# A change to a kernel

A Trainium2 kernel in raw Bass. Each change is traced through the code before it is run; then its result is given, and at the end why.

## The inputs

From the reference program:

~~~python
D_MODEL = 1024
BATCH = 1
SEQ = 256
DEPTH = 2
N_BRANCH = 4
MIX_W = 256
SGU_GROUPS = 4
SGU_CHUNK = 128
N_Q_HEADS = 4
N_KV_HEADS = 2
HEAD_DIM = 64
WINDOW = 128
ROT_DIM = HEAD_DIM // 4
ROPE_THETA = 500000.0
SHORT_CONV = 3
CONFORMER_CONV = 31
N_GROUPS = 4
EXPERTS_PER_GROUP = 4
N_EXPERTS = N_GROUPS * EXPERTS_PER_GROUP
TOP_K = 2
D_EXPERT = 256
EPS = 1e-6
IN_WIDTHS = (MIX_W, MIX_W,
             N_Q_HEADS * HEAD_DIM, N_KV_HEADS * HEAD_DIM, N_KV_HEADS * HEAD_DIM,
             MIX_W, MIX_W, MIX_W,
             MIX_W, MIX_W)
D_IN = sum(IN_WIDTHS)
kernel_name = 'hybrid_gated_branches_hier_moe'
_drawn_inputs = setup_inputs
def setup_inputs(seed: int = 0) -> dict:
    key = jax.random.key(seed)
    ks = jax.random.split(key, 32)
    L = DEPTH
    f32 = jnp.float32
    def nrm(k, shape, scale):
        return jax.random.normal(k, shape, dtype=f32) * scale
    def gain(k, shape):
        return 1.0 + nrm(k, shape, 0.02)
    return {
        'x': nrm(ks[0], (BATCH, SEQ, D_MODEL), 1.0),
        'positions': jnp.broadcast_to(jnp.arange(SEQ, dtype=jnp.int32)[None], (BATCH, SEQ)),
        'norm1_g': gain(ks[1], (L, D_MODEL)),
        'w_in': nrm(ks[2], (L, D_MODEL, D_IN), D_MODEL ** -0.5),
        'sgu_ln_g': gain(ks[3], (L, MIX_W)),
        'sgu_ln_b': nrm(ks[4], (L, MIX_W), 0.02),
        'sgu_w': nrm(ks[5], (L, SGU_GROUPS, SGU_CHUNK, SGU_CHUNK), SGU_CHUNK ** -0.5),
        'sgu_b': gain(ks[6], (L, SGU_GROUPS, SGU_CHUNK)),
        'q_norm_g': gain(ks[7], (L, HEAD_DIM)),
        'k_norm_g': gain(ks[8], (L, HEAD_DIM)),
        'sinks': nrm(ks[9], (L, N_Q_HEADS), 0.5),
        'conv3_w': nrm(ks[10], (L, SHORT_CONV, MIX_W), SHORT_CONV ** -0.5),
        'conv31_w': nrm(ks[11], (L, CONFORMER_CONV, MIX_W), CONFORMER_CONV ** -0.5),
        'conv31_b': nrm(ks[12], (L, MIX_W), 0.02),
        'cnorm_g': gain(ks[13], (L, MIX_W)),
        'cnorm_b': nrm(ks[14], (L, MIX_W), 0.02),
        'w_branch': nrm(ks[15], (L, N_BRANCH, MIX_W, D_MODEL), MIX_W ** -0.5),
        'w_gate': nrm(ks[16], (L, D_MODEL, N_BRANCH * D_MODEL), D_MODEL ** -0.5),
        'b_gate': nrm(ks[17], (L, N_BRANCH * D_MODEL), 0.02),
        'w_o': nrm(ks[18], (L, D_MODEL, D_MODEL), D_MODEL ** -0.5),
        'norm2_g': gain(ks[19], (L, D_MODEL)),
        'w_group': nrm(ks[20], (L, D_MODEL, N_GROUPS), D_MODEL ** -0.5),
        'b_group': nrm(ks[21], (L, N_GROUPS), 0.01),
        'w_expert': nrm(ks[22], (L, D_MODEL, N_EXPERTS), D_MODEL ** -0.5),
        'b_expert': nrm(ks[23], (L, N_EXPERTS), 0.01),
        'w_e_gate': nrm(ks[24], (L, N_EXPERTS, D_MODEL, D_EXPERT), D_MODEL ** -0.5),
        'w_e_up': nrm(ks[25], (L, N_EXPERTS, D_MODEL, D_EXPERT), D_MODEL ** -0.5),
        'w_e_down': nrm(ks[26], (L, N_EXPERTS, D_EXPERT, D_MODEL), D_EXPERT ** -0.5),
    }
def setup_inputs(seed=0):
    import zlib
    import numpy as np
    out = dict(_drawn_inputs(seed))
    spreads = {}
    factors = {'sgu_ln_g': 20.708,
     'sgu_ln_b': 13.836,
     'q_norm_g': 4.017,
     'k_norm_g': 6.623,
     'sinks': 69.518,
     'cnorm_g': 12.097,
     'cnorm_b': 12.986,
     'b_gate': 3.25,
     'b_group': 90.123,
     'b_expert': 20.924,
     'sgu_b': 5.951,
     'norm2_g': 3.518}
    for name, (base, spread) in spreads.items():
        noise = np.random.default_rng([zlib.crc32(name.encode()), seed]).standard_normal(out[name].shape)
        drawn = base * np.exp(spread * noise) if base else spread * noise
        out[name] = __import__('jax').numpy.asarray(drawn.astype(out[name].dtype))
    for name, factor in factors.items():
        out[name] = (out[name] * factor).astype(out[name].dtype)
    return out
~~~

## The kernel

This version passes the check below. Parts that the changes do not touch are left out, as marked.

~~~python
from contextlib import ExitStack
import numpy as np
import concourse.bass as bass
from concourse import mybir
F32 = mybir.dt.float32
F32R = mybir.dt.float32r
I32 = mybir.dt.int32
ALU = mybir.AluOpType
ACT = mybir.ActivationFunctionType
AX = mybir.AxisListType.X
P = 128
EPS = 1e-6
ROPE_THETA = 500000.0
NEG = -1.0e30
RAW = 4
PART = 4
UNIT = 2048
DMAS = 2
def trunk(nc, x_in, positions, norm1_g, w_in, sgu_ln_g, sgu_ln_b, sgu_w, sgu_b, q_norm_g, k_norm_g, sinks,
          conv3_w, conv31_w, conv31_b, cnorm_g, cnorm_b, w_branch, w_gate, b_gate, w_o,
          norm2_g, w_group, b_group, w_expert, b_expert, w_e_gate, w_e_up, w_e_down, out):
    DEPTH, D, D_IN = w_in.shape
    SEQ = x_in.shape[1]
    T = SEQ // P
    KT = D // P
    NBR, MIX = w_branch.shape[1], w_branch.shape[2]
    CT = MIX // P
    GS = sgu_w.shape[1]
    HD = q_norm_g.shape[1]
    NQ = sinks.shape[1]
    NKV = (D_IN - 7 * MIX - NQ * HD) // (2 * HD)
    NH = NQ + NKV
    ROT = HD // 4
    HALF = ROT // 2
    K3, K31 = conv3_w.shape[1], conv31_w.shape[1]
    NG = w_group.shape[2]
    NE = w_expert.shape[2]
    EPG = NE // NG
    F = w_e_gate.shape[3]
    FT = F // P
    NR = NG + NE
    assert (T, KT, CT, GS, NQ, NG, EPG, FT) == (2, 8, 2, 4, 4, 4, 4, 2) and SEQ == 256
    units_a = [("in", b, h) for b in range(4) for h in range(2)] + [("in_last", 4, h) for h in range(2)]
    GB = [0, 2, 4, 6, 1, 3, 5, 7]
# ... lines 45 to 50 left out
    NA, NM = len(units_a), len(units_m)
    assert all(n % r == 0 for n in (NA, NM) for r in (RAW, PART))
    G0, O0 = 10, 32
    GQ = [n for n, u in enumerate(units_a) if u[0] == "gate_q"]
    YU = [n for n, u in enumerate(units_a) if u[0] == "branch"]
    AHEAD = PART - 1
    def width(n, moe):
        kind = "gu" if moe else units_a[n][0]
        return UNIT // 2 if kind in ("in_last", "gate_q") else UNIT
    class At:
        def __init__(self, l, passes, moe):
            self.l, self.passes, self.moe = l, passes, moe
        def unit(self, n):
            return (self.l + 1) * NA + self.passes * NM + n if self.moe else self.l * NA + self.passes * NM + n
        def ring(self, n):
            return self.unit(n) + 1
        def slot(self, n, ring):
            return n % ring
        def landed(self, n):
            layers = self.l + 1 if self.moe else self.l
            return 16 * DMAS * (layers * (NA // RAW) + self.passes * (NM // RAW) + n // RAW + 1)
    with ExitStack() as ctx:
        def sb(name, shape, dt=F32):
            return ctx.enter_context(nc.sbuf_tensor(name, shape, dt))
        def sem(name):
            return ctx.enter_context(nc.semaphore(name))
# ... lines 77 to 105 left out
        NROW = K31 + 3 + K3
        rows = sb("rows", [NROW, MIX])
        BR = NBR * KT
# ... lines 109 to 113 left out
        ones = sb("ones", [P, P])
# ... lines 115 to 122 left out
        mhalf = sb("mhalf", [P, 16])
        warm = sb("warm", [1, 1])
        posi = sb("posi", [P, T], I32)
        cos_sin = sb("cos_sin", [P, 2, T, HALF])
        ssq = sb("ssq", [P, T])
        ssqh = sb("ssqh", [P, T, 2])
        ms1 = sb("ms1", [P, T])
        rs1 = sb("rs1", [P, T])
# ... lines 131 to 139 left out
        def take(n):
            at_small[0] += n
            return small[:, at_small[0] - n:at_small[0]]
        r1 = take(24 * T).rearrange("p (i t) -> p i t", t=T)
        r4 = take(12 * T * NG).rearrange("p (i t g) -> p i t g", t=T, g=NG)
# ... lines 145 to 152 left out
        tab = sb("tab", [P, 3, 8], I32)
        h_hi = a_hi[:, :].rearrange("p (k s) -> p k s", k=KT)
        h_lo = a_lo[:, :].rearrange("p (k s) -> p k s", k=KT)
        xt_hi = a_hi[:, :].rearrange("p (t k s) -> p t k s", t=T, k=KT)
# ... lines 157 to 186 left out
        Y_BANKS = ((4, 5), (6, 7), (4, 5), (6, 7), (1, 2), (3, 0), (4, 5), (6, 7))
        Y_AFTER = {2: 0, 3: 1, 6: 2, 7: 3}
        O_BANKS = ((1, 2), (3, 0))
        bank = [ctx.enter_context(nc.psum_tensor(f"bank{i}", [P, 512], F32)) for i in range(8)]
        landed = [sem(f"landed{i}") for i in range(RAW)]
        hi_done = sem("hi_done")
        split_done = sem("split_done")
        unit_used = sem("unit_used")
        x_loaded, pos_loaded = [sem(f"x_loaded{t}") for t in range(T)], sem("pos_loaded")
        par_g = sem("par_g")
        par_a, par_r = sem("par_a"), sem("par_r")
        pool_consts = sem("pool_consts")
        stored = sem("stored")
        dve_step = sem("dve_step")
        names = {}
        def S(name):
            if name not in names:
                names[name] = sem(name)
            return names[name]
        DVE_STEPS = 164
        class Steps:
            def __init__(self, eng, s):
                self.eng, self.s, self.n = eng, s, 0
                self.base = 0
            def at(self, base):
                self.base, self.n = base, 0
            def do(self, ins):
                ins.then_inc(self.s, 1)
                self.n += 1
                self.eng.wait_ge(self.s, self.base + self.n)
            def mark(self, ins):
                ins.then_inc(self.s, 1)
                self.n += 1
                return self.n
            def upto(self, n):
                self.eng.wait_ge(self.s, self.base + n)
        block = ctx.enter_context(nc.Block())
        @block.sync
        def _(sp):
            for t in range(T):
                sp.dma_start(x[:, t, :], x_in[0, P * t:P * t + P, :]).then_inc(x_loaded[t], 16)
            sp.dma_start(posi[:, :], positions[0].rearrange("(t p) -> p t", p=P),
                         allow_slow_non_contiguous=True).then_inc(pos_loaded, 16)
            def norm_gains(l):
                sp.dma_start(g1[:, :], norm1_g[l].rearrange("(p c) -> p c", c=KT)).then_inc(par_g, 16)
            def mixer_parameters(l):
                sp.dma_start(lng[:, :], row(sgu_ln_g, l)).then_inc(par_a, 16)
                sp.dma_start(lnb[:, :], row(sgu_ln_b, l)).then_inc(par_a, 16)
                sp.dma_start(sgw[:, :, :], sgu_w[l].rearrange("g t s -> t g s")).then_inc(par_a, 16)
                sp.dma_start(sgb[:, :], sgu_b[l]).then_inc(par_a, 16)
                sp.dma_start(qg[:, :], row(q_norm_g, l)).then_inc(par_a, 16)
                sp.dma_start(kg[:, :], row(k_norm_g, l)).then_inc(par_a, 16)
                sp.dma_start(snk[:, :], row(sinks, l)).then_inc(par_a, 16)
                r = 0
                for w, k in ((conv31_w, K31), (conv31_b, 1), (cnorm_g, 1), (cnorm_b, 1), (conv3_w, K3)):
                    src = w[l] if k > 1 else w[l].unsqueeze(0)
                    sp.dma_start(rows[r:r + k, :], src).then_inc(par_a, 16)
                    r += k
                sp.dma_start(brow[:, :], b_gate[l].rearrange("(r p) -> r p", p=P)).then_inc(par_a, 16)
            def row(w, l):
                return w[l].unsqueeze(0).to_broadcast([P, w.shape[1]])
            def router_parameters(l):
                sp.dma_start(wr[:, :, 0:NG], w_group[l].rearrange("(p c) e -> p c e", c=KT)).then_inc(par_r, 16)
                sp.dma_start(wr[:, :, NG:NR], w_expert[l].rearrange("(p c) e -> p c e", c=KT)).then_inc(par_r, 16)
                sp.dma_start(rb[0:NG, :], b_group[l].unsqueeze(1)).then_inc(par_r, 16)
                sp.dma_start(rb[NG:NR, :], b_expert[l].unsqueeze(1)).then_inc(par_r, 16)
                sp.dma_start(g2[:, :], norm2_g[l].rearrange("(p c) -> p c", c=KT)).then_inc(par_r, 16)
            def load(at, n, kind, i, h, l, e=None, table=False):
                slot = at.slot(n, RAW)
                sp.wait_ge(split_done, at.ring(n))
                if table:
                    sp.wait_ge(S("tab_ready"), l + 1)
                dst = raw[:, slot, :]
                for j in range(DMAS):
                    if kind == "in":
                        d = dst.rearrange("p (c m) -> p c m", c=4)[:, 2 * j:2 * j + 2, :]
                        s = w_in[l].rearrange("(p c) m -> p c m", c=KT)[:, 4 * h + 2 * j:4 * h + 2 * j + 2,
                                                                       512 * i:512 * i + 512]
                    elif kind == "in_last":
                        d = dst[:, 0:1024].rearrange("p (c m) -> p c m", c=4)[:, 2 * j:2 * j + 2, :]
                        s = w_in[l].rearrange("(p c) m -> p c m", c=KT)[:, 4 * h + 2 * j:4 * h + 2 * j + 2,
                                                                       512 * i:512 * i + 256]
                    elif kind == "gate":
                        d = dst.rearrange("p (c m) -> p c m", c=4)[:, 2 * j:2 * j + 2, :]
                        s = w_gate[l].rearrange("(p c) m -> p c m", c=KT)[:, 4 * h + 2 * j:4 * h + 2 * j + 2,
                                                                         512 * i:512 * i + 512]
                    elif kind == "gate_q":
                        d = dst[:, 512 * j:512 * j + 512]
                        s = w_gate[l].rearrange("(p c) m -> p c m", c=KT)[:, 2 * h + j, 512 * i:512 * i + 512]
                    elif kind == "branch":
                        d = dst.rearrange("p (r m) -> p r m", m=256)[:, 4 * j:4 * j + 4, :]
                        s = w_branch[l].rearrange("n (c p) m -> p (n c) m", p=P)[:, 4 * j:4 * j + 4, 256 * i:256 * i + 256]
                    elif kind == "out":
                        d = dst[:, 1024 * j:1024 * j + 1024]
                        s = w_o[l, P * (i + j):P * (i + j + 1), :]
                    elif kind == "gu":
                        d = dst[:, 1024 * j:1024 * j + 1024].rearrange("p (c f) -> p c f", c=4)
                        w = (w_e_gate, w_e_up)[j]
                        s = w[l, e].rearrange("(p c) f -> p c f", c=KT)[:, 4 * h:4 * h + 4, :]
                    else:
                        d = dst[:, 1024 * j:1024 * j + 1024]
                        s = w_e_down[l, e, P * j:P * j + P, :]
                    sp.dma_start(d, s).then_inc(landed[slot], 16)
            def first_units(at, l):
                for n in range(AHEAD):
                    load(at, n, *units_a[n], l)
            norm_gains(0)
            first_units(At(0, 0, False), 0)
            mixer_parameters(0)
            router_parameters(0)
            sp.wait_ge(S("tab_zero"), 1)
            for l in range(DEPTH):
                before = sp.value_load(tab[0:1, 0, 7:8], min_val=0, max_val=DEPTH * (NG + 1)) if l else 0
                at = At(l, before, False)
                for n in range(AHEAD, NA):
                    load(at, n, *units_a[n], l)
                with sp.Fori(0, NG - 1) as g:
                    at = At(l, before + g, True)
                    for n, (kind, i, h) in enumerate(units_m):
                        load(at, n, kind, i, h, l, g * EPG + i, table=n == NM - 1)
                npass = sp.value_load(tab[0:1, 0, 6:7], min_val=NG, max_val=NG + 1)
                with sp.Fori(NG - 1, npass) as p:
                    g = sp.value_load(tab[0:1, 0, bass.ds(p, 1)], min_val=0, max_val=NG - 1)
                    at = At(l, before + p, True)
                    for n, (kind, i, h) in enumerate(units_m):
                        load(at, n, kind, i, h, l, g * EPG + i)
                nxt = (l + 1) % DEPTH
                first_units(At(l + 1, before + npass, False), nxt)
                if l < DEPTH - 1:
                    sp.wait_ge(S("x_mid"), 4 * (l + 1))
# ... lines 317 to 328 left out
        def _(pool):
            k = [0]
            def step(ins):
                ins.then_inc(pool_consts, 1)
                k[0] += 1
                pool.wait_ge(pool_consts, k[0])
            g = nc.gpsimd
            step(g.memset(ones[:, :], 1.0))
            step(g.memset(ident[:, :], 0.0))
            step(g.affine_select(out=ident[:, :], in_=ident[:, :], compare_op=ALU.not_equal, fill=1.0, base=0,
                                 pattern=[[-1, P]], channel_multiplier=1))
            step(g.memset(mhalf[:, :], -0.5))
            def power(ready, dst, src, width, done, l):
                pool.wait_ge(S(ready), l + 1)
                g.tensor_tensor(dst, src, mhalf[:, 0:width], ALU.pow).then_inc(S(done), 1)
            def power1(l):
                for t in range(T):
                    pool.wait_ge(S("n1_ms"), T * l + t + 1)
                    g.tensor_tensor(rs1[:, t:t + 1], ms1[:, t:t + 1], mhalf[:, 0:1], ALU.pow).then_inc(S("n1_rs"), 1)
            power1(0)
            step(g.affine_select(out=below[:, :], in_=ones[:, :], compare_op=ALU.is_ge, fill=0.0, base=-1,
                                 pattern=[[1, P]], channel_multiplier=-1))
            step(g.affine_select(out=upto[:, :], in_=ones[:, :], compare_op=ALU.is_ge, fill=0.0, base=0,
                                 pattern=[[1, P]], channel_multiplier=-1))
            step(g.memset(amask[:, :], 0.0))
            step(g.affine_select(out=amask[:, 0:P], in_=amask[:, 0:P], compare_op=ALU.is_ge, fill=NEG, base=-1,
                                 pattern=[[1, P]], channel_multiplier=-1))
            step(g.affine_select(out=amask[:, P:2 * P], in_=amask[:, P:2 * P], compare_op=ALU.is_ge, fill=NEG, base=0,
                                 pattern=[[-1, P]], channel_multiplier=1))
            step(g.iota(iota[:, :], pattern=[[1, 512]], base=0, channel_multiplier=0,
                        allow_small_or_imprecise_dtypes=True))
            step(g.iota(icol[:, :], pattern=[[P, NG]], base=0, channel_multiplier=1,
                        allow_small_or_imprecise_dtypes=True))
            step(g.iota(widx[:, 0, :], pattern=[[-1, NG]], base=NG, channel_multiplier=0,
                        allow_small_or_imprecise_dtypes=True))
            step(g.iota(widx[:, 1, :], pattern=[[1, NG]], base=0, channel_multiplier=0,
                        allow_small_or_imprecise_dtypes=True))
            step(g.iota(widx[:, 2, :], pattern=[[1, NG]], base=1, channel_multiplier=0,
                        allow_small_or_imprecise_dtypes=True))
            step(g.memset(widx[:, 2, NG - 1:NG], 0.0))
            step(g.memset(sgsel[:, :], 1.0))
            w = MIX // GS
            step(g.affine_select(out=sgsel[:, :], in_=sgsel[:, :], compare_op=ALU.is_ge, fill=0.0, base=0,
                                 pattern=[[1, MIX]], channel_multiplier=-w))
            step(g.affine_select(out=sgsel[:, :], in_=sgsel[:, :], compare_op=ALU.is_ge, fill=0.0, base=w - 1,
                                 pattern=[[-1, MIX]], channel_multiplier=w))
            for l in range(DEPTH):
                power("v_ms", v_rs[:, :], v_ss[:, :], T, "v_rs_done", l)
                power("qk_ms", qkrs[:, :], qkss[:, :], T * NH, "qk_rs", l)
                power("n2_ms", rstd[:, :], ssq[:, :], T, "n2_rs", l)
                if l < DEPTH - 1:
                    power1(l + 1)
            pool.drain()
        @block.scalar
        def _(act):
            a = nc.scalar
            def hi(at, n):
                slot = at.slot(n, RAW)
                act.wait_ge(landed[slot], at.landed(n))
                act.wait_ge(unit_used, at.ring(n))
                w = width(n, at.moe)
                a.activation(w_hi[:, at.slot(n, PART), 0:w], raw[:, slot, 0:w], ACT.Copy).then_inc(hi_done, 1)
            def used(at, n):
                act.wait_ge(unit_used, at.unit(n) + PART + 1)
            def pass_tokens(half, slot):
                a.activation(g_hi[:, 4 * half:4 * half + 4, :], xg[:, 4 * half:4 * half + 4, bass.ds(slot, P)],
                             ACT.Copy).then_inc(S("gp_hi"), 1)
            def scale_rows(l, n, t):
                act.wait_ge(S(n + "_rs"), l + 1)
                a.activation(xn[:, t, :, :], x[:, t, :].rearrange("q (p c) -> q c p", c=KT), ACT.Identity,
                             scale=rstd[:, t:t + 1]).then_inc(S(n + "_xa"), 1)
            def square(t, h):
                a.activation(xnf[:, D * t + 512 * h:D * t + 512 * h + 512], x[:, t, 512 * h:512 * h + 512], ACT.Square,
                             accum_out=ssqh[:, t, h:h + 1]).then_inc(S("n1_ssq"), 1)
            act.wait_ge(S("ssq_zero"), 1)
            for t in range(T):
                act.wait_ge(x_loaded[t], 16)
                a.activation(xnf[:, D * t:D * t + D], x[:, t, :], ACT.Square,
                             accum_out=ssqh[:, t, 0:1]).then_inc(S("n1_ssq"), 2)
            hi(At(0, 0, False), 0)
            act.wait_ge(S("tab_zero"), 1)
            for l in range(DEPTH):
                act.wait_ge(par_g, 16 * (l + 1))
                for k in range(KT):
                    act.wait_ge(S("n1_t"), 4 * l + k % 4 + 1)
                    if k >= 4:
                        act.wait_ge(S("h_lo_done"), KT * l + k - 3)
                    a.activation(h_hi[:, k, :], bank[4 + k % 4][:, 256 * (k // 4):256 * (k // 4) + 256], ACT.Identity,
                                 scale=g1[:, k:k + 1]).then_inc(S("h_hi_done"), 1)
                before = act.value_load(tab[0:1, 0, 7:8], min_val=0, max_val=DEPTH * (NG + 1)) if l else 0
                at = At(l, before, False)
                if l == 0:
                    hi(at, 1)
                    hi(at, 2)
                    act.wait_ge(S("angles"), 1)
                    a.activation(cos_sin[:, :, :, :], rope[:, 0, 0:2, 0:2, :], ACT.Sin).then_inc(S("rope_ready"), 1)
                for n in range(AHEAD, 6):
                    hi(at, n)
                used(at, 1)
# ... lines 428 to 450 left out
                def gate(i):
                    h, n = i // NBR, i % NBR
                    used(at, GQ[3] if i == 7 else G0 + 2 * i + 1)
                    if i == 0:
                        act.wait_ge(S("cols_done"), l + 1)
                    for f in range(4):
                        if i == 6 and f == 0:
                            act.wait_ge(S("o_done"), l + 1)
                        k = 4 * h + f
                        a.activation(gates[:, h, n, f, :], bank[(2 * i + f // 2 + 1) % 4][:, 256 * (f % 2):256 * (f % 2) + 256],
                                     ACT.Sigmoid, bias=bgc[:, KT * n + k:KT * n + k + 1]).then_inc(S("gates_done"), 1)
# ... lines 462 to 482 left out
                gate(3)
                for i, b in enumerate((7, 4, 5)):
                    act.wait_ge(S("p_tp"), 3 * l + i + 1)
                    a.activation(p_t[:, 4 * i:4 * i + 4, :].rearrange("p a s -> p (a s)"), bank[b][:, :],
# ... lines 487 to 497 left out
                a.activation(d_sig[:, :, :].rearrange("p c s -> p (c s)"), d_acc[:, :, :].rearrange("p c s -> p (c s)"),
                             ACT.Square).then_inc(S("dsq_done"), 1)
                hi(at, 24)
                act.wait_ge(S("dv_done"), l + 1)
# ... lines 502 to 513 left out
                def merged_hi(k):
                    used(at, GQ[k // 2])
                    act.wait_ge(S("m_sum"), KT * l + k + 1)
                    a.activation(h_hi[:, k, :], prod[:, k % 2, 2, :], ACT.Copy).then_inc(S("m_hi_done"), 1)
                hi(at, 27)
                gate(6)
# ... lines 520 to 573 left out
                with act.Fori(0, npass) as p:
                    tile = act.value_load(tab[0:1, 1, bass.ds(p + 1, 1)], min_val=0, max_val=NG - 1)
                    PP = before + p
                    at = At(l, PP, True)
                    def silu(e):
                        act.wait_ge(unit_used, at.unit((1, 3, 6, 9)[e]) + PART + 1)
                        a.activation(sil[:, e % 2, :], bank[6 + e % 2][:, 0:F], ACT.Silu).then_inc(S("sil_done"), 1)
                    def hidden(e):
                        act.wait_ge(S("hid_tp"), EPG * PP + e + 1)
                        a.activation(hd_hi[:, e % 2, :, :].rearrange("p f s -> p (f s)"), bank[6 + e % 2][:, 0:F],
                                     ACT.Copy).then_inc(S("hd_hi_done"), 1)
                    a.activation(warm[:, 0:1], ones[0:1, 0:1], ACT.Silu)
                    hi(at, 3)
                    hi(at, 4)
# ... lines 588 to 602 left out
                    pass_tokens(1, tile * P)
                    ahead = At(l, PP + 1, True)
                    hi(ahead, 0)
                    hidden(3)
# ... lines 607 to 618 left out
        def _(dve):
            v = nc.vector
            step = Steps(dve, dve_step)
            def lo(at, n):
                slot, part = at.slot(n, RAW), at.slot(n, PART)
                dve.wait_ge(hi_done, at.unit(n) + 1)
                w = width(n, at.moe)
                v.tensor_tensor(w_lo[:, part, 0:w], raw[:, slot, 0:w], w_hi[:, part, 0:w].bitcast(F32),
                                ALU.subtract).then_inc(split_done, 1)
            def pass_low(passes, half, slot):
                dve.wait_ge(S("gp_hi"), 2 * passes + half + 1)
                k = slice(4 * half, 4 * half + 4)
                v.tensor_tensor(g_lo[:, k, :], xg[:, k, bass.ds(slot, P)], g_hi[:, k, :].bitcast(F32),
                                ALU.subtract).then_inc(S("gp_lo"), 1)
            def bc(ap, shape, axis):
                return ap.unsqueeze(axis).to_broadcast(shape)
            v.memset(ssqh[:, :, :], 0.0).then_inc(S("ssq_zero"), 1)
            v.memset(dpad[:, :, 0:K31 - 1], 0.0).then_inc(split_done, RAW)
            v.memset(bx[:, 0, 0:K3 - 1], 0.0).then_inc(unit_used, PART)
            v.memset(bx[:, 1, 0:K3 - 1], 0.0)
            v.memset(zero[:, :].bitcast(F32), 0.0).then_inc(S("zero_done"), 1)
            step.do(v.memset(tab_f[:, :, :], 0.0))
            v.tensor_copy(tab[:, :, :], tab_f[:, :, :]).then_inc(S("tab_zero"), 1)
            def rstd_input(l, n):
                dve.wait_ge(S(n + "_ssq"), T * (l + 1))
                v.tensor_scalar(ssq[:, :], ssq[:, :], 1.0 / D, EPS, ALU.mult, ALU.add).then_inc(S(n + "_ms"), 1)
            def scale_rows(l, n, t):
                dve.wait_ge(S(n + "_rs"), l + 1)
                v.tensor_scalar(xn[:, t, :, :], x[:, t, :].rearrange("q (p c) -> q c p", c=KT), rstd[:, t:t + 1], None,
                                ALU.mult).then_inc(S(n + "_xd"), 1)
            def rstd_rows(l):
                for t in range(T):
                    dve.wait_ge(S("n1_ssq"), 2 * T * l + 2 * t + 2)
                    v.tensor_scalar(ms1[:, t:t + 1], ssqh[:, t, 0:1], ssqh[:, t, 1:2], float(D * EPS), ALU.add,
                                    ALU.add).then_inc(S("n1_ms"), 1)
                for t in range(T):
                    dve.wait_ge(S("n1_rs"), T * l + t + 1)
                    v.tensor_scalar(xn[:, t, :, :], x[:, t, :].rearrange("q (p c) -> q c p", c=KT), rs1[:, t:t + 1],
                                    float(D ** 0.5), ALU.mult, ALU.mult).then_inc(S("n1_x"), 1)
            rstd_rows(0)
            lo(At(0, 0, False), 0)
            def rope_angles():
                dve.wait_ge(pos_loaded, 16)
                ang = rope[:, 0, 0:2, 0:2, :]
                cyc = rope[:, 1, 0:2, 0:2, :]
                posf = v_mu
                step.do(v.tensor_copy(posf[:, :], posi[:, :]))
                inv = [float(np.float32(ROPE_THETA ** (-2.0 * j / ROT))) for j in range(HALF)]
                for j in range(HALF):
                    step.do(v.tensor_scalar(ang[:, 1, :, j], posf[:, :], inv[j], None, ALU.mult))
                step.do(v.tensor_scalar(cyc[:, 1], ang[:, 1], float(np.float32(1 / (2 * np.pi))), None, ALU.mult))
                step.do(v.tensor_scalar(cyc[:, 0], cyc[:, 1], 0.25, None, ALU.add))
                big = float(1.5 * 2 ** 23)
                step.do(v.tensor_scalar(cyc, cyc, big, None, ALU.add))
                step.do(v.tensor_scalar(cyc, cyc, big, None, ALU.subtract))
                step.do(v.tensor_copy(ang[:, 0], ang[:, 1]))
                c1 = 6.28125
                c2 = float(np.float32(np.floor((2 * np.pi - c1) * 2 ** 20) / 2 ** 20))
                c3 = float(np.float32(2 * np.pi - c1 - c2))
                for c in (c1, c2, c3):
                    step.do(v.scalar_tensor_tensor(out=ang, in0=cyc, scalar=-c, in1=ang, op0=ALU.mult, op1=ALU.add))
                step.do(v.tensor_scalar(ang[:, 0], ang[:, 0], float(np.float32(np.pi / 2)), None, ALU.add))
                pi = float(np.float32(3.1415925))
                v.tensor_scalar(ang, ang, pi, -pi, ALU.min, ALU.max).then_inc(S("angles"), 1)
            def first_tables():
                dve.wait_ge(pool_consts, 18)
                for i in range(3):
                    step.do(v.tensor_copy(tab_f[:, i, 0:NG], widx[:, 1, :]))
            for l in range(DEPTH):
                for k in range(KT):
                    dve.wait_ge(S("h_hi_done"), KT * l + k + 1)
                    v.scalar_tensor_tensor(out=h_lo[:, k, :], in0=bank[4 + k % 4][:, 256 * (k // 4):256 * (k // 4) + 256],
                                           scalar=g1[:, k:k + 1], in1=h_hi[:, k, :].bitcast(F32),
                                           op0=ALU.mult, op1=ALU.subtract).then_inc(S("h_lo_done"), 1)
                before = dve.value_load(tab[0:1, 0, 7:8], min_val=0, max_val=DEPTH * (NG + 1)) if l else 0
                at = At(l, before, False)
                if l == 0:
                    lo(at, 1)
                    lo(at, 2)
                    rope_angles()
                    first_tables()
                    n_first = step.n
                step.at(n_first + DVE_STEPS * l)
                lo(at, 3)
                lo(at, 4)
                lo(at, 5)
                dve.wait_ge(S("sgw_tp"), l + 1)
                v.tensor_tensor(sgw_t[:, :, :], bank[4][:, :].rearrange("p (g t) -> p g t", g=GS),
                                bc(upto[:, :], [P, GS, P], 1), ALU.mult).then_inc(S("sgw_done"), 1)
                dve.wait_ge(S("cols_tp"), l + 1)
                v.tensor_copy(pcols[:, :], bank[5][:, 0:CT * NROW + BR]).then_inc(S("cols_done"), 1)
                dve.wait_ge(S("win_act"), 7 * l + 2)
                step.do(v.tensor_scalar(v_mu[:, :], v_mu[:, :], -1.0 / MIX, None, ALU.mult))
# ... lines 712 to 747 left out
                cs, sn = (bc(cos_sin[:, i, :, :], [P, T, NH, HALF], 2) for i in range(2))
                for i, (aa, bb) in enumerate(((x1, cs), (x2, sn), (x2, cs), (x1, sn))):
                    step.do(v.tensor_tensor(rope[:, i], aa, bb, ALU.mult))
                step.do(v.tensor_tensor(x1, rope[:, 0], rope[:, 1], ALU.subtract))
                v.tensor_tensor(x2, rope[:, 2], rope[:, 3], ALU.add).then_inc(S("qk_done"), 1)
                lo(at, 11)
                used = lambda n: dve.wait_ge(unit_used, at.unit(n) + PART + 1)
                used(7)
                dve.wait_ge(S("win_act"), 7 * l + 6)
# ... lines 757 to 855 left out
                def merged_low(k):
                    dve.wait_ge(S("m_hi_done"), KT * l + k + 1)
                    v.tensor_tensor(h_lo[:, k, :], prod[:, k % 2, 2, :], h_hi[:, k, :].bitcast(F32),
                                    ALU.subtract).then_inc(S("m_lo_done"), 1)
# ... lines 860 to 933 left out
                def first_max(dst, val, m, i):
                    step.do(v.tensor_reduce(m, val, AX, ALU.max))
                    step.do(v.tensor_tensor(dst, val, b4(m), ALU.is_equal))
                    step.do(v.tensor_tensor(dst, dst, wi(0), ALU.mult))
                    step.do(v.tensor_reduce(r1[:, i, :], dst, AX, ALU.max))
                    step.do(v.tensor_tensor(dst, dst, b4(r1[:, i, :]), ALU.is_equal))
# ... lines 940 to 1014 left out
                with dve.Fori(0, npass) as p:
# ... lines 1016 to 1018 left out
                    PP = before + p
                    at = At(l, PP, True)
                    cwf2 = cwt.rearrange("p q e -> p (q e)")
                    def hidden(e):
                        dve.wait_ge(S("sil_done"), EPG * PP + e + 1)
                        v.scalar_tensor_tensor(out=hid[:, e % 2, :], in0=sil[:, e % 2, :],
                                               scalar=cwf2[:, bass.ds(cw * EPG + e, 1)], in1=bank[6 + e % 2][:, F:2 * F],
                                               op0=ALU.mult, op1=ALU.mult).then_inc(S("hid_done"), 1)
                    def hidden_lo(e):
                        dve.wait_ge(S("hd_hi_done"), EPG * PP + e + 1)
                        v.tensor_tensor(hd_lo[:, e % 2, :, :].rearrange("p f s -> p (f s)"), bank[6 + e % 2][:, 0:F],
                                        hd_hi[:, e % 2, :, :].rearrange("p f s -> p (f s)").bitcast(F32),
                                        ALU.subtract).then_inc(S("hd_lo_done"), 1)
# ... lines 1032 to 1049 left out
                    hidden_lo(3)
                    ahead = At(l, PP + 1, True)
                    lo(ahead, 0)
                    lo(ahead, 1)
# ... lines 1054 to 1071 left out
        def _(pe):
            mm = nc.tensor.matmul
            tp = nc.tensor.transpose
            def ready(at, n):
                pe.wait_ge(split_done, at.unit(n) + RAW + 1)
            def three(ps, a2, b2, first, last, shared=False):
                mm(ps, a2[0], b2[0], start=first, stop=False, skip_group_check=shared)
                mm(ps, a2[1], b2[0], start=False, stop=False, skip_group_check=shared)
                return mm(ps, a2[0], b2[1], start=False, stop=last, skip_group_check=shared)
            def parts(at, n, shape, **kw):
                s = at.slot(n, PART)
                return [w[:, s, :].rearrange(shape, **kw) for w in (w_hi, w_lo)]
            def both(pair, *ix):
                return [w[(slice(None),) + ix] for w in pair]
            def keep_warm(b, n):
                for _ in range(n):
                    mm(bank[b][:, 0:P], ones[:, :], ones[:, :], start=True, stop=True)
            H = [h_hi, h_lo]
            pe.wait_ge(pool_consts, 3)
            pe.wait_ge(S("zero_done"), 1)
            pe.wait_ge(S("tab_zero"), 1)
            for l in range(DEPTH):
                keep_warm(4, 16 if l else 14)
                for t in range(T):
                    pe.wait_ge(S("n1_x"), T * l + t + 1)
                    for k in (0, 4, 1, 5, 2, 6, 3, 7):
                        c = 256 * (k // 4) + P * t
                        last = tp(bank[4 + k % 4][:, c:c + P], xn[:, t, k, :], ident[:, :])
                        if t == T - 1 and k >= 4:
                            last.then_inc(S("n1_t"), 1)
                before = pe.value_load(tab[0:1, 0, 7:8], min_val=0, max_val=DEPTH * (NG + 1)) if l else 0
                at = At(l, before, False)
                def parameter_columns():
                    if l == 0:
                        pe.wait_ge(pool_consts, 18)
                    pe.wait_ge(par_a, 16 * 13 * (l + 1))
                    for g in range(GS):
                        last = tp(bank[4][:, P * g:P * g + P], sgw[:, g, :], ident[:, :])
                    last.then_inc(S("sgw_tp"), 1)
                    for c in range(CT):
                        last = tp(bank[5][:, NROW * c:NROW * c + NROW], rows[:, P * c:P * c + P], ident[0:NROW, 0:NROW])
                    last = tp(bank[5][:, CT * NROW:CT * NROW + BR], brow[:, :], ident[0:BR, 0:BR])
                    last.then_inc(S("cols_tp"), 1)
                def tokens(job, b2, k, t, first, last, col=0, n=512, shared=False):
                    return three(bank[job][:, col:col + n], both(H, k, slice(P * t, P * t + P)), b2, first, last, shared)
                def channels(job, wp, k, kk, f, first, last):
                    fb = f % 2
                    return three(bank[job][:, 256 * fb:256 * fb + 256], both(wp, kk, slice(P * f, P * f + P)),
                                 both(H, k), first and fb == 0, last, True)
                for b in range(4):
                    for h in range(2):
                        n = 2 * b + h
                        if h == 0 and b >= 2:
                            pe.wait_ge(S("win_act"), 7 * l + 2 * (b - 1))
                        if n == 2:
                            parameter_columns()
                        ready(at, n)
                        wp = parts(at, n, "p (c m) -> p c m", c=4)
                        for kk in range(4):
                            k = 4 * h + kk
                            fi, la = k == 0, k == KT - 1
                            if b == 0:
                                pe.wait_ge(S("h_lo_done"), KT * l + k + 1)
                                for f in range(2):
                                    channels(0, wp, k, kk, f, fi, la)
                                for t in range(T):
                                    last = tokens(1, both(wp, kk, slice(256, 512)), k, t, fi and t == 0, la,
                                                  256 * t, 256, True)
                            elif b == 1:
                                for t in range(T):
                                    last = tokens(2 + t, both(wp, kk), k, t, fi, la)
                            else:
                                for f in range(4):
                                    last = channels(2 * (b % 2) + f // 2, wp, k, kk, f, fi, la)
                        last.then_inc(unit_used, 1)
                pe.wait_ge(S("win_act"), 7 * l + 5)
                for h in range(2):
                    ready(at, 8 + h)
                    wp = [w[:, 0:4, :] for w in parts(at, 8 + h, "p (c m) -> p c m", c=8)]
                    for kk in range(4):
                        for f in range(2):
                            last = channels(0, wp, 4 * h + kk, kk, f, h == 0 and kk == 0, 4 * h + kk == KT - 1)
                    last.then_inc(unit_used, 1)
                def gate_free(b, i):
                    if b == 0 and i == 0:
                        pe.wait_ge(S("win_act"), 7 * l + 6)
                    elif b == 0:
                        pe.wait_ge(S("win_dve"), 2 * l + 1)
                    elif b == 1 and i == 0:
                        pe.wait_ge(S("win_dve"), 2 * l + 2)
                    elif b == 1:
                        pe.wait_ge(S("win_act"), 7 * l + 7)
                    else:
                        pe.wait_ge(S("gates_done"), 32 * l + 4 * (b - 2) + 2 * i + 2)
                def gate_unit(b, n, k0, tiles):
                    ready(at, n)
                    wp = parts(at, n, "p (c m) -> p c m", c=4)
                    for kk in range(tiles):
                        k = k0 + kk
                        for f in range(4):
                            if k == 0 and f % 2 == 0:
                                gate_free(b, f // 2)
                            last = channels((2 * b + f // 2 + 1) % 4, wp, k, kk, f, k == 0, k == KT - 1)
                    last.then_inc(unit_used, 1)
                def gate_block(b):
                    for h in range(2):
                        gate_unit(b, G0 + 2 * b + h, 4 * h, 4)
# ... lines 1179 to 1187 left out
                def score(ps, h, tq, tk):
                    r = slice(HD * (h // 2), HD * (h // 2) + HD)
                    return mm(ps, qk_t[r, tq, P * (h % 2):P * (h % 2) + P], qk_t[r, tk, 2 * P:3 * P], start=True, stop=True)
                pe.wait_ge(S("sgw_done"), l + 1)
                pe.wait_ge(S("cols_done"), l + 1)
# ... lines 1193 to 1205 left out
                for c in range(CT):
                    for t in range(T):
                        o = slice(SEQ * c + P * t, SEQ * c + P * t + P)
                        mm(bank[7][:, o], sgsel[:, P * c:P * c + P], sgb[:, :], start=True, stop=False,
                           skip_group_check=True)
                        for j in range(2):
                            g = 2 * c + j
                            last = mm(bank[7][64 * j:64 * j + 64, o], v_n[:, t, 64 * g:64 * g + 64], sgw_t[:, g, :],
                                      start=False, stop=True, skip_group_check=True)
                last.then_inc(S("z_done"), 1)
                gate_block(2)
# ... lines 1217 to 1230 left out
                for c in range(CT):
                    last = mm(bank[4][:, 0:SEQ], ones[:, :], d_acc[:, c, :], start=c == 0, stop=c == CT - 1)
                last.then_inc(S("dsum_done"), 1)
                for h in range(NQ):
                    kv, r = h // 2, slice(64 * (h % 2), 64 * (h % 2) + 64)
                    vv = lambda t: qkv[:, t, (NH + kv) * HD:(NH + kv + 1) * HD]
                    o = SEQ * (h // 2)
                    mm(bank[6][r, o:o + P], vv(0), p_t[:, h, :], start=True, stop=True)
                    mm(bank[6][r, o + P:o + 2 * P], vv(0), p_t[:, 4 + 2 * h, :], start=True, stop=False)
                    last = mm(bank[6][r, o + P:o + 2 * P], vv(1), p_t[:, 5 + 2 * h, :], start=False, stop=True)
                last.then_inc(S("o_done"), 1)
                gate_unit(5, G0 + 10, 0, 4)
# ... lines 1243 to 1247 left out
                Y = [y_hi, y_lo]
                def branch_slice(k):
# ... lines 1250 to 1262 left out
                    for n in range(NBR):
# ... lines 1264 to 1267 left out
                        if n == 1:
                            last.then_inc(S("y_a"), 1)
                    last.then_inc(unit_used if k % 2 else S("y_b"), 1)
                gate_unit(6, G0 + 12, 0, 4)
                branch_slice(0)
# ... lines 1273 to 1280 left out
                def project(k, t, h):
                    wp = parts(at, O0 + k // 2, "p (c m) -> p c m", c=2)
                    return three(bank[O_BANKS[t][h]][:, :], both(H, k, slice(P * t, P * t + P)),
                                 both(wp, k % 2, slice(512 * h, 512 * h + 512)), k == 0, k == KT - 1)
                def project_half(t, k):
                    if t == 0:
                        pe.wait_ge(S("m_lo_done"), KT * l + k + 1)
                        ready(at, O0 + k // 2)
                    for h in range(2):
                        last = project(k, t, h)
                    return last
# ... lines 1292 to 1295 left out
                for k in range(4):
                    last = project_half(1, k)
                    if k % 2:
                        last.then_inc(unit_used, 1)
                for k in range(6, KT):
                    last = project_half(0, k)
                last.then_inc(S("o_half"), 1)
                for h in range(2):
                    for k in range(4, KT):
                        last = project(k, 1, h)
                        if h == 1 and k % 2:
                            last.then_inc(unit_used, 1)
                    if h == 0:
                        last.then_inc(S("o_part"), 1)
# ... lines 1310 to 1331 left out
                mm(bank[2][:, 2 * NG:3 * NG], ones[:, :], r4[:, 3, 0, :], start=True, stop=False)
                mm(bank[2][:, 2 * NG:3 * NG], ones[:, :], r4[:, 3, 1, :], start=False, stop=True).then_inc(S("rank_done"), 1)
                pe.wait_ge(S("sel_done"), T * (l + 1))
                pe.wait_ge(S("xt_lo_done"), T * (l + 1))
# ... lines 1336 to 1357 left out
                last.then_inc(S("cw_done"), 1)
                def scatter(final=False):
                    for i in range(4):
                        t, h = i // 2, i % 2
                        if final and i == 2:
                            last.then_inc(S("scat_half"), 1)
                        for zz in (z_hi, z_lo):
                            last = mm(bank[i][:, :], sel_t[:, P * t:P * t + P], zz[:, 512 * h:512 * h + 512],
                                      start=False, stop=zz is z_lo, skip_group_check=True)
                    last.then_inc(S("scattered"), 1)
                npass = pe.value_load(tab[0:1, 0, 6:7], min_val=NG, max_val=NG + 1)
                with pe.Fori(0, npass) as p:
                    PP = before + p
                    at = At(l, PP, True)
                    G = [g_hi, g_lo]
                    HD_ = [hd_hi, hd_lo]
                    def gate_up(e, h, n):
                        if e == 0:
                            pe.wait_ge(S("gp_lo"), 2 * (PP + l) + h + 1)
                        ready(at, n)
                        wp = parts(at, n, "p (w c f) -> p w c f", w=2, c=4)
                        for c in range(4):
                            k = 4 * h + c
                            last = three(bank[6 + e % 2][:, :].rearrange("p (w f) -> p w f", w=2), both(G, k),
                                         [w[:, :, c, :] for w in wp], k == 0, k == KT - 1)
                        last.then_inc(unit_used, 1)
                    def hidden_tp(e):
                        pe.wait_ge(S("hid_done"), EPG * PP + e + 1)
                        for f in range(FT):
                            last = tp(bank[6 + e % 2][:, P * f:P * f + P], hid[:, e % 2, P * f:P * f + P], ident[:, :])
                        last.then_inc(S("hid_tp"), 1)
                    def down(e, n):
                        ready(at, n)
                        pe.wait_ge(S("hd_lo_done"), EPG * PP + e + 1)
                        wp = parts(at, n, "p (c m) -> p c m", c=FT)
                        for h in range(2):
                            if e == EPG - 1 and h == 1:
                                last.then_inc(S("y_bank"), 1)
                            for f in range(FT):
                                last = three(bank[4 + h][:, :], both(HD_, e % 2, f), both(wp, f, slice(512 * h, 512 * h + 512)),
                                             e == 0 and f == 0, e == EPG - 1 and f == FT - 1)
                        last.then_inc(unit_used, 1)
                    gate_up(0, 0, 0)
                    gate_up(0, 1, 1)
# ... lines 1402 to 1419 left out
_INS = ['x', 'positions', 'norm1_g', 'w_in', 'sgu_ln_g', 'sgu_ln_b', 'sgu_w', 'sgu_b', 'q_norm_g', 'k_norm_g', 'sinks',
        'conv3_w', 'conv31_w', 'conv31_b', 'cnorm_g', 'cnorm_b', 'w_branch', 'w_gate', 'b_gate', 'w_o',
        'norm2_g', 'w_group', 'b_group', 'w_expert', 'b_expert', 'w_e_gate', 'w_e_up', 'w_e_down']
def kernel(**inputs):
# ... lines 1424 to 1427 left out
    for name in _INS:
        a = np.ascontiguousarray(inputs[name])
        arrays[f"in_{name}"] = a
        args.append(nc.dram_tensor(f"in_{name}", a.shape, mybir.dt.from_np(a.dtype), kind="ExternalInput").ap())
    args.append(nc.dram_tensor("out_x", inputs["x"].shape, F32, kind="ExternalOutput").ap())
# ... lines 1433 to 1436 left out
~~~

## The check

Each version is built for the chip and then run in the instruction-level simulator with its race detector on. The run must end, and the outputs must be finite and agree with the reference within bounds. A version can fail by a data race, a semaphore race, a deadlock, NaN or inf, wrong values, a read of memory that it has not written, or a refusal by the build. The simulator fills memory that was never written with NaN and refuses most reads of bytes that still belong to an earlier tile. The race detector takes semaphore waits and drains, with what follows from them, as order. Queue order serves between TensorE's matmuls and transposes, except in the row-tile case below; on another engine it does not order a compute instruction's write after an earlier compute instruction's read, whatever the distance. It also counts as data races, when nothing orders them, two engines on one PSUM bank and 32-partition quadrant, reads included; two matmuls from different row tiles of one tiling mode into one bank and quadrant; and two Pool instructions in which different Q7 cores both read or both write the same 16 partitions, the cores being counted from each operand's start partition. A wait on an engine's compute instruction covers its earlier compute instructions. Most reads of SBUF or PSUM bytes last written under another tensor's name are refused, padding included.

## Change 1, to the kernel above

~~~diff
--- before.py
+++ after.py
@@ -225,8 +225,6 @@
         def _(sp):
             for t in range(T):
                 sp.dma_start(x[:, t, :], x_in[0, P * t:P * t + P, :]).then_inc(x_loaded[t], 16)
-            sp.dma_start(posi[:, :], positions[0].rearrange("(t p) -> p t", p=P),
-                         allow_slow_non_contiguous=True).then_inc(pos_loaded, 16)
             def norm_gains(l):
                 sp.dma_start(g1[:, :], norm1_g[l].rearrange("(p c) -> p c", c=KT)).then_inc(par_g, 16)
             def mixer_parameters(l):
@@ -287,11 +285,14 @@
                         d = dst[:, 1024 * j:1024 * j + 1024]
                         s = w_e_down[l, e, P * j:P * j + P, :]
                     sp.dma_start(d, s).then_inc(landed[slot], 16)
-            def first_units(at, l):
-                for n in range(AHEAD):
+            def first_units(at, l, n0=0):
+                for n in range(n0, AHEAD):
                     load(at, n, *units_a[n], l)
+            load(At(0, 0, False), 0, *units_a[0], 0)
             norm_gains(0)
-            first_units(At(0, 0, False), 0)
+            first_units(At(0, 0, False), 0, 1)
+            sp.dma_start(posi[:, :], positions[0].rearrange("(t p) -> p t", p=P),
+                         allow_slow_non_contiguous=True).then_inc(pos_loaded, 16)
             mixer_parameters(0)
             router_parameters(0)
             sp.wait_ge(S("tab_zero"), 1)
@@ -400,6 +401,8 @@
             def square(t, h):
                 a.activation(xnf[:, D * t + 512 * h:D * t + 512 * h + 512], x[:, t, 512 * h:512 * h + 512], ACT.Square,
                              accum_out=ssqh[:, t, h:h + 1]).then_inc(S("n1_ssq"), 1)
+            act.wait_ge(pool_consts, 1)
+            a.activation(warm[:, 0:1], ones[0:1, 0:1], ACT.Square)
             act.wait_ge(S("ssq_zero"), 1)
             for t in range(T):
                 act.wait_ge(x_loaded[t], 16)
@@ -656,7 +659,6 @@
                     v.tensor_scalar(xn[:, t, :, :], x[:, t, :].rearrange("q (p c) -> q c p", c=KT), rs1[:, t:t + 1],
                                     float(D ** 0.5), ALU.mult, ALU.mult).then_inc(S("n1_x"), 1)
             rstd_rows(0)
-            lo(At(0, 0, False), 0)
             def rope_angles():
                 dve.wait_ge(pos_loaded, 16)
                 ang = rope[:, 0, 0:2, 0:2, :]
@@ -690,6 +692,8 @@
                     v.scalar_tensor_tensor(out=h_lo[:, k, :], in0=bank[4 + k % 4][:, 256 * (k // 4):256 * (k // 4) + 256],
                                            scalar=g1[:, k:k + 1], in1=h_hi[:, k, :].bitcast(F32),
                                            op0=ALU.mult, op1=ALU.subtract).then_inc(S("h_lo_done"), 1)
+                    if l == 0 and k == 3:
+                        lo(At(0, 0, False), 0)
                 before = dve.value_load(tab[0:1, 0, 7:8], min_val=0, max_val=DEPTH * (NG + 1)) if l else 0
                 at = At(l, before, False)
                 if l == 0:
@@ -1099,6 +1103,8 @@
                         last = tp(bank[4 + k % 4][:, c:c + P], xn[:, t, k, :], ident[:, :])
                         if t == T - 1 and k >= 4:
                             last.then_inc(S("n1_t"), 1)
+                if l == 0:
+                    keep_warm(3, 6)
                 before = pe.value_load(tab[0:1, 0, 7:8], min_val=0, max_val=DEPTH * (NG + 1)) if l else 0
                 at = At(l, before, False)
                 def parameter_columns():
@@ -1118,6 +1124,27 @@
                     fb = f % 2
                     return three(bank[job][:, 256 * fb:256 * fb + 256], both(wp, kk, slice(P * f, P * f + P)),
                                  both(H, k), first and fb == 0, last, True)
+                def first_products(at, n, h, wp):
+                    ks = [4 * h + kk for kk in range(4)]
+                    pe.wait_ge(hi_done, at.unit(n) + 1)
+                    for kk, k in enumerate(ks):
+                        pe.wait_ge(S("h_lo_done"), KT * l + k + 1)
+                        for hp in H:
+                            for f in range(2):
+                                mm(bank[0][:, 256 * f:256 * f + 256], wp[0][:, kk, P * f:P * f + P], hp[:, k, :],
+                                   start=k == 0 and f == 0 and hp is h_hi, stop=False, skip_group_check=True)
+                            for t in range(T):
+                                mm(bank[1][:, 256 * t:256 * t + 256], hp[:, k, P * t:P * t + P], wp[0][:, kk, 256:512],
+                                   start=k == 0 and t == 0 and hp is h_hi, stop=False, skip_group_check=True)
+                    ready(at, n)
+                    for kk, k in enumerate(ks):
+                        for f in range(2):
+                            mm(bank[0][:, 256 * f:256 * f + 256], wp[1][:, kk, P * f:P * f + P], h_hi[:, k, :],
+                               start=False, stop=k == KT - 1, skip_group_check=True)
+                        for t in range(T):
+                            last = mm(bank[1][:, 256 * t:256 * t + 256], h_hi[:, k, P * t:P * t + P], wp[1][:, kk, 256:512],
+                                      start=False, stop=k == KT - 1, skip_group_check=True)
+                    return last
                 for b in range(4):
                     for h in range(2):
                         n = 2 * b + h
@@ -1125,8 +1152,11 @@
                             pe.wait_ge(S("win_act"), 7 * l + 2 * (b - 1))
                         if n == 2:
                             parameter_columns()
+                        wp = parts(at, n, "p (c m) -> p c m", c=4)
+                        if l == 0 and b == 0:
+                            first_products(at, n, h, wp).then_inc(unit_used, 1)
+                            continue
                         ready(at, n)
-                        wp = parts(at, n, "p (c m) -> p c m", c=4)
                         for kk in range(4):
                             k = 4 * h + kk
                             fi, la = k == 0, k == KT - 1
~~~

### Trace

1. The hunks, in order.
- H1: the `posi` DMA (`pos_loaded`) leaves its early place on SP.
- H2: unit 0 is loaded before `norm_gains(0)`; units 1 and 2 follow through `n0=1`; the `posi` DMA comes after them. Touches `raw`, `landed`, `split_done`, `par_g`.
- H3: ScalarE waits `pool_consts >= 1`, then reads `ones[0:1, 0:1]` and writes `warm`.
- H4: `lo(At(0, 0, False), 0)` is removed after `rstd_rows(0)` on VectorE.
- H5: the same `lo` is placed after `h_lo` step k = 3 of layer 0. Touches `w_lo`, `hi_done`, `split_done`.
- H6: `keep_warm(3, 6)` in layer 0, writing `bank[3][:, 0:128]`.
- H7: `first_products`, matmuls into banks 0 and 1, waits on `hi_done`, `h_lo_done`, `split_done`.
- H8: layer 0, b = 0 (n = 0, 1) uses `first_products`; `parts` moves ahead of `ready`.

2. H1, H2. Can SP stall before the moved DMAs? `load` waits `split_done >= at.ring(n)` = 1, 2, 3 for n = 0, 1, 2. The `dpad` memset adds RAW = 4 near the start of VectorE with no wait ahead of it, so all three pass. `posi` is read only in `rope_angles` after `dve.wait_ge(pos_loaded, 16)`, and `g1` after `act.wait_ge(par_g, 16 * (l + 1))`. Each `landed[slot]` still gets two increments of 16, and `landed(0)` = 16·2·1 = 32. The later `first_units(At(l + 1, ...), nxt)` takes the default `n0=0`. No count changes.

3. H3, the read. `ones` is written by `step(g.memset(ones[:, :], 1.0))`, the first increment of `pool_consts`; the wait for 1 covers it. That memset needs nothing from ScalarE, so no cycle forms. Operands are fp32 SBUF at partition 0. `Square` is in the function list of the Trainium skill page "ScalarE: Activation LUTs". No accumulator output is requested.

4. H3, the write. Is the new write to `warm` ordered before the next one, `a.activation(warm[:, 0:1], ones[0:1, 0:1], ACT.Silu)` in the expert loop? Queue order is not claimed. The following Square activations increment `n1_ssq`; a wait on them covers the earlier `warm` write. Chain: VectorE waits `n1_ssq`, increments `n1_ms`; Pool increments `n1_rs`; VectorE increments `n1_x`; TensorE increments `n1_t`; ScalarE waits `S("n1_t")` in the layer loop, long before the expert loop. The two writes are ordered. Any use of `warm` in left-out ScalarE lines also lies after that wait.

5. H4, H5. The one wait in `lo`, `hi_done >= unit(0) + 1` = 1, moves with it. `rstd_rows(0)` and the `h_lo` loop have their own waits. Does the new place close a cycle? ScalarE runs `hi(At(0, 0, False), 0)` before its `h_hi` loop, needing `landed[0] >= 32` and `unit_used >= 1` (the `bx` memset gives 4). So `hi_done` = 1 arrives before any `h_hi_done`. ScalarE at k = 4..7 waits `h_lo_done >= k - 3` = 1..4; VectorE has issued steps 0..3 before `lo`, so those pass. `split_done` sequence stays 4, then 5 (lo 0), 6 (lo 1), 7 (lo 2), all from VectorE in the same order. SP's `load` of n = 3 needs 4, n = 4 (slot 0) needs 5, that is lo 0 finished reading `raw[:, 0]`. Neighbours: `h_lo` steps read banks 4–7 and `h_hi`, write `h_lo`; `lo` touches `raw`, `w_hi`, `w_lo`. Disjoint.

6. H7, n = 0, h = 0. `pe.wait_ge(hi_done, 1)` covers `w_hi[:, 0]` = `wp[0]`. For k = 0..3, `h_lo_done >= 1..4` covers `h_lo[:, k]`, and through VectorE's wait `h_hi_done >= k + 1` also `h_hi[:, k]`. `wp[1]` is first read after `ready(at, 0)`: `split_done >= 0 + 4 + 1` = 5, produced by the moved `lo`. TensorE and VectorE both only read `w_hi` meanwhile. The last matmul increments `unit_used` 4 → 5, once as before.

7. H7, n = 1, h = 1. `hi_done >= 2` comes from `hi(at, 1)` after ScalarE's `h_hi` loop, needing `landed[1] >= 32` and `unit_used >= 2`; both hold without TensorE. `h_lo_done >= 5..8` for k = 4..7; `ready` needs 6, from `lo(at, 1)`. `unit_used` → 6. Reuse: `hi(at, 4)` rewrites slot 0 after `unit_used >= 5`, which covers every matmul of unit 0. Can different increments meet the new `hi_done` waits? All come from ScalarE, one per unit in order; VectorE waits on the same values. TensorE is one more waiter on a counter that is never cleared in the printed lines.

8. H7, arithmetic. The old `three` gave, for `channels`, w_hi·h_hi, w_lo·h_hi, w_hi·h_lo, and for `tokens` h_hi·w_hi, h_lo·w_hi, h_hi·w_lo. The new code gives w_hi against both `H` parts, then w_lo against `h_hi`: the same three terms per k. Shapes: bank 0 takes `wp[:, kk, 128f:128f+128]` ([128,128]) with `hp[:, k, :]` ([128,256]) into columns 256f; bank 1 takes a [128,128] token slice with `wp[:, kk, 256:512]` into columns 256t. Indices match the old ones. Operand tensors are the same, so dtypes are unchanged.

9. H7, written-bits. The Trainium skill page "PSUM — Partial Sum Buffer" states that a starting matmul clears the bits of the whole bank on the quadrants written, and that a second start would wipe another group's bits. Order at k = 0, `hp is h_hi` (`H` holds that object): bank 0 f = 0 start, clears all, writes 0:256; f = 1 no start, bits clear, overwrites 256:512; bank 1 t = 0 start; t = 1 overwrites. Every later matmul adds. For h = 1, k ≥ 4, so no start. One start per bank, and it is first. `stop` is set at k = 7 on the w_lo matmuls, the last write to each of the four regions; all carry `skip_group_check=True`.

10. H6. Does bank 3 clash? `ones` is covered by `pe.wait_ge(pool_consts, 3)`. At that time ScalarE and VectorE read banks 4–7 only (`bank[4 + k % 4]`). The next writer of bank 3 is `tokens(2 + t, ...)` at b = 1, t = 1: `start=fi` at k = 0 over columns 0:512, overwriting the 128.0 values. Both are TensorE matmuls with 128 rows, so queue order serves. Readers of bank 3 come after unit waits later than n = 2. In layer 0 nothing used bank 3 earlier. The six matmuls carry no increment and sit after the `n1_t` increments.

11. H8. `parts` only builds access patterns, so moving it above `ready` issues nothing. The `continue` skips the old `ready`, `h_lo_done` waits and `unit_used` increment, each reproduced in `first_products`. `parameter_columns` at n = 2 writes banks 4 and 5 after TensorE waited `h_lo_done >= 8` in unit 1, which covers VectorE's reads and, by the chain, ScalarE's. Readers of banks 0 and 1 wait in `used(at, 1)`: `unit_used >= 1 + 4 + 1` = 6. Layer 1 takes the old path. The readers after `used(at, 1)` are partly left out and unchanged.

12. Weighing. No race, cycle, unwritten read or changed sum was found. The riskiest new access is TensorE reading `w_hi` before `ready`, closed by `pe.wait_ge(hi_done, at.unit(n) + 1)`; next is the `warm` write, closed by the `n1_ssq` to `n1_t` chain. Only the summation order changes, at fp32 rounding level, which could matter only through a near-tie in routing. The version is expected to pass.

Verdict before the run: it passes the check (chance of passing: 90 in 100).

### Result

The version passed the check.

## Why change 1 passed

A near version failed with a data race:

~~~text
RaceCondition: Single-core race (core 0)
WRITE(ssqh) without proper synchronization with prior op READ(ssqh) which is Activation instruction #1, but this WRITE is only synchronized with Activation instructions through #0.
Prior Instruction I-1058 : ACT Activation wait:S[ssq_zero]>=1 out=[dt.float32@warm_set:[[1, 1], [1, 1]]] in=[dt.float32@ssqh_set:[[4, 1], [1, 1]], 0, 1, 0] func=ActivationFunctionType.Square 
Current Instruction I-1060 : ACT Activation out=[dt.float32@xn_set:[[2048, 128], [1, 1024]], dt.float32@ssqh_set:[[4, 128], [1, 1]]] in=[dt.float32@x_set:[[2048, 128], [1, 1024]], 0, 1, 0] func=ActivationFunctionType.Square  update:S[n1_ssq]+=2
~~~

From that version to this one:

~~~diff
--- before.py
+++ after.py
@@ -402,6 +402,7 @@
                 a.activation(xnf[:, D * t + 512 * h:D * t + 512 * h + 512], x[:, t, 512 * h:512 * h + 512], ACT.Square,
                              accum_out=ssqh[:, t, h:h + 1]).then_inc(S("n1_ssq"), 1)
+            act.wait_ge(pool_consts, 1)
+            a.activation(warm[:, 0:1], ones[0:1, 0:1], ACT.Square)
             act.wait_ge(S("ssq_zero"), 1)
-            a.activation(warm[:, 0:1], ssqh[0:1, 0, 0:1], ACT.Square)
             for t in range(T):
                 act.wait_ge(x_loaded[t], 16)
~~~

The fragile spot is the new warm-up activation on ScalarE, which stands just ahead of the `Square` activations. In the near version it read `ssqh[0:1, 0, 0:1]` (I-1058). The following I-1060 writes `accum_out=ssqh[:, t, 0:1]`, which at t = 0 includes that element. Between the two stands only `act.wait_ge(x_loaded[t], 16)`, a DMA semaphore that covers no ScalarE instruction. Hence the message: WRITE(ssqh) not synchronized with the prior READ(ssqh). The rule comes from the check and the message: queue order on ScalarE does not order a write after an earlier read.

This version reads `ones[0:1, 0:1]`. Its only printed writer is `step(g.memset(ones[:, :], 1.0))`, the first increment of `pool_consts`, covered by `act.wait_ge(pool_consts, 1)`. No printed line writes `ones` afterwards, so no printed write follows the read. The `accum_out` line also stands in the passing kernel, where no ScalarE read of `ssqh` precedes it and `act.wait_ge(S("ssq_zero"), 1)` orders it after the memset.

The other tight place, `first_products` reading `wp[0]` before `ready`, is held by `pe.wait_ge(hi_done, at.unit(n) + 1)`; removing that wait is not run. The Trainium skill's page "PSUM — Partial Sum Buffer" calls the ScalarE queue strict FIFO.

The trace in hindsight. Steps 3, 6, 7 and 9 carried the outcome; these values recount correctly (`landed(0)` = 32 in step 2, `split_done` 5 and 6, `unit_used` 5 and 6, one start per bank). Step 3 checked the write before the read of `ones` but did not ask whether a write follows it, which is the fault the near version met on `ssqh`. Step 12 ranked the `w_hi` read and the `warm` write and omitted that source operand. Steps 4, 10 and 11 rested partly on left-out lines (other uses of `warm`, readers of banks 0, 1 and 3); the pass settles those for the simulator, and also step 12's doubt about a routing near-tie for these inputs.

To carry over. When a dummy or warm-up activation is added on ScalarE in raw Bass, check its source both ways: which wait covers the write before it, and whether a later instruction, an `accum_out` on the same engine included, writes those bytes without a wait that covers the read.
